# A change to a kernel

A Trainium2 kernel in raw Bass. Each change is traced through the code before it is run; then its result is given, and at the end why.

## The inputs

From the reference program:

~~~python
D_MODEL = 1024
BATCH = 1
SEQ = 256
DEPTH = 2
GDN_HEADS = 4
GDN_DK = 128
GDN_DV = 128
CONV_WIDTH = 4
GDN_CHUNK = 64
ATT_HEADS = 4
ATT_DH = 128
IDX_HEADS = 4
IDX_DH = 64
TOPK_MAX = 256
Q_BLOCK = 128
GLA_HEADS = 4
GLA_DK = D_MODEL // 2 // GLA_HEADS
GLA_DV = D_MODEL // GLA_HEADS
GLA_RANK = 16
GLA_TAU = 16.0
GLA_CHUNK = 64
N_GROUPS = 4
EXPERTS_PER_GROUP = 8
N_EXPERTS = N_GROUPS * EXPERTS_PER_GROUP
TOP_K_EXPERTS = 2
D_EXPERT = 512
MOE_BLOCK = 128
ROPE_THETA = 10000.0
EPS = 1e-6
GDN_QK = GDN_HEADS * GDN_DK
GDN_V = GDN_HEADS * GDN_DV
ATT_W = ATT_HEADS * ATT_DH
EVEN_SPLITS = [GDN_QK, GDN_QK, GDN_V, GDN_V, GDN_HEADS, GDN_HEADS,
               ATT_W, ATT_W, ATT_W, IDX_HEADS * IDX_DH, IDX_DH, IDX_HEADS]
EVEN_IN = int(sum(EVEN_SPLITS))
EVEN_MIX = GDN_V + ATT_W
ODD_SPLITS = [GLA_HEADS * GLA_DK, GLA_HEADS * GLA_DK, GLA_HEADS * GLA_DV,
              GLA_HEADS * GLA_DV, GLA_RANK]
ODD_IN = int(sum(ODD_SPLITS))
ODD_MIX = GLA_HEADS * GLA_DV
def setup_inputs(seed=0):
    out = dict(first_inputs(seed))
    for name, value in second_inputs(seed + 1).items():
        if name != "x":
            out[name + "_2"] = value
    return out
def setup_inputs(seed=0):
    import zlib
    import numpy as np
    out = dict(_drawn_inputs(seed))
    spreads = {}
    factors = {'norm_mix': 2.814,
     'gdn_dt_bias': 8.0,
     'gdn_out_norm': 6.363,
     'gla_b_gate2': 3.718,
     'gla_out_norm': 8.0,
     'router_group_b': 8.0,
     'router_exp_b': 5.638,
     'b_gate_2': 8.0,
     'b_forget_2': 64.0,
     'mla_q_norm_2': 8.0,
     'mla_kv_norm_2': 8.0,
     'conv_b_2': 5.904,
     'conv_ln_g_2': 7.117,
     'conv_ln_b_2': 8.0,
     'b_router_group_2': 8.0,
     'b_router_expert_2': 7.271}
    for name, (base, spread) in spreads.items():
        noise = np.random.default_rng([zlib.crc32(name.encode()), seed]).standard_normal(out[name].shape)
        drawn = base * np.exp(spread * noise) if base else spread * noise
        out[name] = jnp.asarray(drawn.astype(out[name].dtype))
    for name, factor in factors.items():
        out[name] = (out[name] * factor).astype(out[name].dtype)
    return out
~~~

## The kernel

This version passes the check below. Parts that the changes do not touch are left out, as marked.

~~~python
from contextlib import ExitStack
import concourse.bass as bass
import concourse.mybir as mybir
import numpy as np
ALU = mybir.AluOpType
ACT = mybir.ActivationFunctionType
F32 = mybir.dt.float32
I32 = mybir.dt.int32
U32 = mybir.dt.uint32
AX = mybir.AxisListType
P = 128
D = 1024
KD = D // P
S = 256
NT = S // P
# ... lines 16 to 28 left out
TAKEN = -3.3e38
OFF = -1.0e30
ADA = 6 * D // 512
# ... lines 32 to 38 stand in the diff
    upper = i[:, None] <= i[None, :]
    keys, q = np.arange(S), np.arange(S)
    causal = np.where(keys[None, :] <= q[:, None], 0.0, NEG)
# ... lines 42 to 52 left out
    inv = np.zeros((P, 3))
    inv[:, 0] = np.tile(fa, 2)
    inv[:, 1] = np.tile(fi, 4)
    inv[64:96, 2] = np.tile(fm, 2)
# ... lines 57 to 59 left out
    c = {
        "ident": np.eye(P),
# ... lines 62 to 121 left out
class Engine:
# ... lines 123 to 128 left out
    def skip(self, name, n=1):
        base, k = self.seen.setdefault(name, (0, 0))
        self.seen[name] = (base, k + n)
    def due(self, name, n=1):
        if self.loops:
            assert name in self.loops[-1][0] or n == 0, f"{name} in a loop"
        self.skip(name, n)
        return self.value(name)
# ... lines 137 to 147 left out
            base, n = saved[name]
            self.seen[name] = (base, n + passes * k)
# ... lines 150 to 156 stand in the diff
mats_ready scales_ready tri_ready tri_read kv_ready kv_read
state_ready wstate_ready vnew_ready dstate_ready scan_out scan_read
# ... lines 159 to 167 left out
def build(nc, a, vec_at, vec_w, out):
    ctx = ExitStack()
    with ctx:
        slab_words = NR * SLOT + vec_w + 2 * KD * S + 2 * S + 18517
        slab = ctx.enter_context(nc.sbuf_tensor("slab", [P, slab_words], F32))
        psum = ctx.enter_context(nc.psum_tensor("psum", [P, 8, 512], F32))
        sems = {n: ctx.enter_context(nc.semaphore(n)) for n in SIGNALS}
# ... lines 175 to 191 left out
        XO = VEC + vec_w
        xT = view(XO, KD, S)
        HO = XO + KD * S
        hT = view(HO, KD, S)
# ... lines 196 to 199 left out
        def v(name, *dims):
            at, n = vec_at[name]
            return view(VEC + at, *(dims or (n,)))
        ident, ones = v("ident"), v("ones")
        small = v("small")
        EPS6, EPS5, ONE, LQ, ZERO = (small[:, j:j + 1] for j in range(5))
# ... lines 206 to 214 left out
        def over(ap, *dims):
            return ap.unsqueeze(1).broadcast_to([ap.shape[0], *dims, ap.shape[-1]])
        def along(ap, n):
            return ap.unsqueeze(len(ap.shape)).broadcast_to([*ap.shape, n])
        mm = nc.tensor.matmul
        V, A, G = nc.vector, nc.scalar, nc.gpsimd
# ... lines 221 to 297 left out
        def _(sp):
            early = max(sum(vec_at[n]) for n in EARLY)
            sp.dma_start(vec[:, 0:early], a["vec"][:, 0:early]).then_inc(sems["inputs_in"], 16)
            sp.dma_start(xT, a["xT"].rearrange("(k p) n -> p k n", p=P)).then_inc(sems["inputs_in"], 16)
            at = [0, 0, [None] * NR]
            def fill(f, free):
# ... lines 304 to 306 left out
                for dst, src in f(s):
                    sp.dma_start(dst, src).then_inc(sems[f"slot{s}"], 16)
# ... lines 309 to 314 left out
            def experts(l, kind, pass_fills, free):
# ... lines 316 to 318 left out
                with sp.Fori(1, passes) as i:
                    for j, f in enumerate(pass_fills(l, i)):
                        s = (at[0] + j) % NR
                        sp.wait_ge(sems["unit_done"], (i - 1) * units + (first + free[j]))
                        for dst, src in f(s):
                            sp.dma_start(dst, src).then_inc(sems[f"slot{s}"], 16)
# ... lines 325 to 340 left out
            for n in range(2):
                sp.wait_ge(sems["norm_ready"], (norms - 1) * KD + half * (n + 1))
                sp.dma_start(out[half * P * n:half * P * n + half * P, :].rearrange("(k p) n -> p k n", p=P),
                             xT[:, half * n:half * n + half, :]).then_inc(sems["stored"], 16)
            sp.wait_ge(sems["stored"], 32)
        PER = AO
        modc = view(PER, 48)
        coef = view(PER + 48, KD)
# ... lines 349 to 352 left out
        rstd = view(PER + 288, 2, S)
# ... lines 354 to 363 left out
        class Units:
# ... lines 365 to 371 left out
            def bank(self):
# ... lines 373 to 377 left out
        def pe_features(u, s, src, c0, first=None):
            b = u.bank()
            for j in range(2):
                for k in range(KD):
                    if first is not None and j == 0:
                        q = first
                        q.e.wait_ge(sems["norm_ready"], q.due("norm_ready"))
                    ins = mm(psum[:, b, S * j:S * j + S], sl(s, KD)[:, k, c0 + P * j:c0 + P * j + P], src[:, k, :],
                             start=(k == 0), stop=(k == KD - 1), skip_group_check=True)
            ins.then_inc(sems["unit_done"], 1)
        def pe_tokens(u, s, src, c0, n, tile, k=KD):
            b = u.bank()
            accumulate(psum[:, b, 0:n], [(src[:, i, P * tile:P * tile + P], sl(s, k)[:, i, c0:c0 + n])
                                         for i in range(k)]).then_inc(sems["unit_done"], 1)
        def act_unit(q, b, dst, func=ACT.Copy, n=512, shape=None, **kw):
# ... lines 393 to 396 left out
            return A.activation(dst, src, func, **kw).then_inc(sems["lin_read"], 1)
        NSQ = view(A0 + 3200, KD, S)
        def act_squares(q, dst, wait=True):
            for b in range(KD // 2):
                if wait:
                    q.e.wait_ge(sems["x_ready"], q.due("x_ready"))
# ... lines 403 to 428 stand in the diff
                q.e.wait_ge(sems["scaled_ready"], q.due("scaled_ready"))
                A.activation(dst[:, k, :], dst[:, k, :], ACT.Identity, bias=shift[:, k:k + 1]).then_inc(sems["norm_ready"], 1)
        def pe_ada_rows(q, bank):
            s = slot(q)
            for r in range(KD // 4):
                for g in range(4):
                    k = 4 * r + g
                    ins = mm(psum[32 * g:32 * g + 32, bank, :], silc[:, k:k + 1].broadcast_to([P, 32]), sl(s, KD)[:, k, :],
                             start=(r == 0), stop=(r == KD // 4 - 1), skip_group_check=True)
            ins.then_inc(sems["unit_done"], 1)
        def pe_ada_columns(q, j, bank):
            q.e.wait_ge(sems["ada_copied"], q.due("ada_copied"))
            for n in range(4):
                ins = mm(psum[:, bank, n:n + 1], ada_rows[:, j % 2, P * n:P * n + P], v("quarters"), start=True, stop=True)
            ins.then_inc(sems["ada_columns"], 1)
        def act_ada_rows(q, j, bank):
            q.e.wait_ge(sems["unit_done"], q.due("unit_done"))
            A.activation(ada_rows[:, j % 2, :], psum[:, bank, :], ACT.Copy).then_inc(sems["ada_copied"], 1)
        def act_ada_columns(q, j, bank):
            q.e.wait_ge(sems["ada_columns"], q.due("ada_columns"))
            A.activation(mod_raw[:, j // ADA, 4 * (j % ADA):4 * (j % ADA) + 4], psum[:, bank, 0:4], ACT.Copy)\
# ... lines 450 to 478 left out
            V.tensor_tensor(modc[:, first:last], mod_raw[:, l, first:last], v(f"ada_b{l}")[:, first:last], ALU.add).then_inc(sems["dve_step"], 1)
            q.e.wait_ge(sems["dve_step"], q.due("dve_step"))
        def dve_coef(q, half, gain):
            V.scalar_tensor_tensor(out=coef, in0=modc[:, 24 * half + 8:24 * half + 16], scalar=1.0, in1=gain,
                                   op0=ALU.add, op1=ALU.mult).then_inc(sems["dve_step"], 1)
            q.e.wait_ge(sems["dve_step"], q.due("dve_step"))
# ... lines 485 to 506 left out
                ins.then_inc(sems["x_ready"], 1)
            q.e.wait_ge(sems["x_ready"], q.due("x_ready", 4))
        class Attention:
# ... lines 510 to 524 left out
                                       op0=ALU.mult, op1=op).then_inc(sems["dve_step"], 1)
                q.e.wait_ge(sems["dve_step"], q.due("dve_step"))
                V.tensor_reduce(self.nmax[:, t, :], lg, AX.X, ALU.max, negate=True).then_inc(sems["max_ready"], 1)
            def act_exp(self, q, t):
                q.e.wait_ge(sems["max_ready"], q.due("max_ready"))
                for j in range(H):
                    ins = A.activation(self.lg[:, t, j, :], self.lg[:, t, j, :], ACT.Exp,
                                       bias=self.nmax[:, t, j:j + 1], accum_out=self.sums[:, t, j:j + 1])
                ins.then_inc(sems["exp_ready"], 1)
            def dve_probs(self, q, t):
                q.e.wait_ge(sems["exp_ready"], q.due("exp_ready"))
                V.reciprocal(self.sums[:, t, :], self.sums[:, t, :]).then_inc(sems["dve_step"], 1)
                q.e.wait_ge(sems["dve_step"], q.due("dve_step"))
# ... lines 538 to 550 left out
            def pe_values(self, q, v_of, out_of):
                q.e.wait_ge(sems["turned_read"], q.due("turned_read"))
                for j in range(H):
                    h = self.order[j]
                    o = out_of(h)
                    mm(o, v_of(h, 0), self.pT[:, j, 0:2, :].rearrange("p a b -> p (a b)"), start=True, stop=False,
                       skip_group_check=True)
# ... lines 558 to 579 left out
        def dve_tables(q):
            inv = v("inv")
            V.tensor_copy(tab_f, tab_pos).then_inc(sems["dve_step"], 1)
            q.e.wait_ge(sems["dve_step"], q.due("dve_step"))
            for j, pos in ((0, 0), (1, 0), (2, 1)):
                V.tensor_scalar(tab_r, tab_f[:, pos, :], inv[:, j:j + 1], None, ALU.mult).then_inc(sems["dve_step"], 1)
                q.e.wait_ge(sems["dve_step"], q.due("dve_step"))
                V.tensor_scalar(tab_k, tab_r, 1.0 / TWO_PI, ROUND, ALU.mult, ALU.add).then_inc(sems["dve_step"], 1)
                q.e.wait_ge(sems["dve_step"], q.due("dve_step"))
                V.tensor_scalar(tab_k, tab_k, ROUND, None, ALU.subtract).then_inc(sems["dve_step"], 1)
                q.e.wait_ge(sems["dve_step"], q.due("dve_step"))
                V.scalar_tensor_tensor(out=tab_r, in0=tab_k, scalar=-C1, in1=tab_r, op0=ALU.mult, op1=ALU.add).then_inc(sems["dve_step"], 1)
                q.e.wait_ge(sems["dve_step"], q.due("dve_step"))
                V.scalar_tensor_tensor(out=tab_r, in0=tab_k, scalar=-C2, in1=tab_r, op0=ALU.mult, op1=ALU.add).then_inc(sems["dve_step"], 1)
                q.e.wait_ge(sems["dve_step"], q.due("dve_step"))
                V.tensor_scalar(tab_arg[:, j, 0, :], tab_r, PI, -PI, ALU.min, ALU.max)
                V.tensor_scalar(tab_r, tab_r, np.pi / 2, None, ALU.add).then_inc(sems["dve_step"], 1)
                q.e.wait_ge(sems["dve_step"], q.due("dve_step"))
                V.tensor_scalar(tab_k, tab_r, PI, -TWO_PI, ALU.is_gt, ALU.mult).then_inc(sems["dve_step"], 1)
                q.e.wait_ge(sems["dve_step"], q.due("dve_step"))
                V.tensor_tensor(tab_r, tab_r, tab_k, ALU.add).then_inc(sems["dve_step"], 1)
                q.e.wait_ge(sems["dve_step"], q.due("dve_step"))
                ins = V.tensor_scalar(tab_arg[:, j, 1, :], tab_r, PI, -PI, ALU.min, ALU.max)
                if j < 2:
                    ins.then_inc(sems["dve_step"], 1)
                    q.e.wait_ge(sems["dve_step"], q.due("dve_step"))
# ... lines 606 to 680 left out
                    ins.then_inc(sems["dve_step"], 1)
                    q.e.wait_ge(sems["dve_step"], q.due("dve_step"))
# ... lines 683 to 704 left out
                V.tensor_tensor(x, x, over(c, n), ALU.mult).then_inc(sems["dve_step"], 1)
                q.e.wait_ge(sems["dve_step"], q.due("dve_step"))
                ins = V.tensor_tensor(x, x, t1[:, 0:n, :], ALU.add)
                if n > 1:
                    ins.then_inc(sems["dve_step"], 1)
                    q.e.wait_ge(sems["dve_step"], q.due("dve_step"))
# ... lines 711 to 730 left out
                    V.tensor_scalar(score, relu[:, n, :], w, None, ALU.mult).then_inc(sems["dve_step"], 1)
                    q.e.wait_ge(sems["dve_step"], q.due("dve_step"))
                else:
                    V.scalar_tensor_tensor(out=score, in0=relu[:, n, :], scalar=w, in1=score,
                                           op0=ALU.mult, op1=ALU.add).then_inc(sems["dve_step"], 1)
                    q.e.wait_ge(sems["dve_step"], q.due("dve_step"))
# ... lines 737 to 742 left out
                V.max(best, work).then_inc(sems["dve_step"], 1)
                q.e.wait_ge(sems["dve_step"], q.due("dve_step"))
                V.match_replace(work, best, work, TAKEN).then_inc(sems["dve_step"], 1)
                q.e.wait_ge(sems["dve_step"], q.due("dve_step"))
            V.tensor_scalar(keep[:, t, :], work, (NEG + TAKEN) / 2, OFF, ALU.is_gt, ALU.mult).then_inc(sems["dve_step"], 1)
            q.e.wait_ge(sems["dve_step"], q.due("dve_step"))
# ... lines 749 to 775 left out
                dve_keep(q, t).then_inc(sems["dve_step"], 1)
                q.e.wait_ge(sems["dve_step"], q.due("dve_step"))
# ... lines 778 to 803 left out
        def act_delta_norm(q):
            A.activation(nsq, cv[:, 0:8, :], ACT.Square).then_inc(sems["sq_ready"], 1)
        def pe_delta_norm(q):
            q.e.wait_ge(sems["sq_ready"], q.due("sq_ready"))
            for j in range(4):
                ins = mm(psum[:, 4 + j, :], ones, nsq[:, 2 * j:2 * j + 2, :].rearrange("p a b -> p (a b)"), start=True, stop=True)
            ins.then_inc(sems["sum_ready"], 1)
        def act_delta_norm2(q):
            q.e.wait_ge(sems["sum_ready"], q.due("sum_ready"))
            A.activation(nsq, banks(4, 4, 2 * H, S), ACT.Ln, bias=EPS6).then_inc(sems["norms_read"], 1)
            q.e.wait_ge(sems["norms_read"], q.due("norms_read"))
            A.activation(nsq[:, 0:H, :], nsq[:, 0:H, :], ACT.Exp, scale=-0.5, bias=LQ)
            A.activation(nsq[:, H:, :], nsq[:, H:, :], ACT.Exp, scale=-0.5, bias=ZERO).then_inc(sems["rstd_ready"], 1)
        def dve_gates(q):
            q.e.wait_ge(sems["lin_read"], q.due("lin_read", 9))
            V.tensor_copy(beta.rearrange("p (t h) -> p t h", t=NT), s12[:, :, 4:8])
            V.tensor_tensor(g1.rearrange("p (t h) -> p t h", t=NT), s12[:, :, 8:12], over(v("dt_bias"), NT), ALU.add).then_inc(sems["dve_step"], 1)
            q.e.wait_ge(sems["dve_step"], q.due("dve_step"))
            V.scalar_tensor_tensor(out=g2, in0=g1, scalar=-1.0, in1=g1, op0=ALU.mult, op1=ALU.max).then_inc(sems["dve_step"], 1)
            q.e.wait_ge(sems["dve_step"], q.due("dve_step"))
# ... lines 824 to 833 left out
            V.tensor_tensor(g1, g1, g3, ALU.add).then_inc(sems["dve_step"], 1)
            q.e.wait_ge(sems["dve_step"], q.due("dve_step"))
# ... lines 836 to 849 left out
        def dve_decay2(q):
            q.e.wait_ge(sems["cums_ready"], q.due("cums_ready"))
            V.tensor_copy(lN, psum[:, 6, TH:2 * TH])
            V.tensor_copy(cN, psum[:, 6, 0:TH]).then_inc(sems["dve_step"], 1)
            q.e.wait_ge(sems["dve_step"], q.due("dve_step"))
# ... lines 855 to 860 left out
            V.tensor_tensor(lN, lN, cN, ALU.subtract).then_inc(sems["decay_pre"], 1)
# ... lines 862 to 868 left out
        def dve_qk(q):
            q.e.wait_ge(sems["conv_silu"], q.due("conv_silu"))
            q.e.wait_ge(sems["rstd_ready"], q.due("rstd_ready"))
# ... lines 872 to 976 left out
        def dve_inverse(q):
# ... lines 978 to 982 left out
            V.tensor_tensor(Lt, b02, blk, ALU.mult).then_inc(sems["dve_step"], 1)
            q.e.wait_ge(sems["dve_step"], q.due("dve_step"))
            V.tensor_tensor(decN, decN, blk, ALU.mult)
            V.tensor_tensor(Pt, over(ident, TH), Lt, ALU.subtract).then_inc(sems["tri_read"], 1)
# ... lines 987 to 1005 left out
            V.tensor_tensor(kv, kv, wide, ALU.subtract).then_inc(sems["tri_read"], 1)
# ... lines 1007 to 1010 left out
        def pe_delta_scan(q):
            q.e.wait_ge(sems["state_ready"], q.due("state_ready"))
            for c in range(NCH):
# ... lines 1014 to 1022 left out
                for h in range(H):
                    o = banks(4, 2, H, S)[:, h, CH * c:CH * c + CH]
                    mm(o, Sst[:, h, :], cv[:, h, CH * c:CH * c + CH], start=True, stop=False, skip_group_check=True)
                    ins = mm(o, vnew[:, h, :], decT[:, t * H + h, CH * par:CH * par + CH], start=False, stop=True,
                             skip_group_check=True)
# ... lines 1028 to 1036 left out
        def dve_delta_scan(q):
# ... lines 1038 to 1040 left out
            for c in range(NCH):
# ... lines 1042 to 1044 left out
                V.tensor_tensor(vnew[r], kv[r, t * H:t * H + H, P:2 * P],
                                psum[r, 0, :].rearrange("p (a b) -> p a b", a=H), ALU.subtract).then_inc(sems["vnew_ready"], 1)
# ... lines 1047 to 1054 left out
            q.skip("dstate_ready")
            q.skip("scan_out")
            q.skip("state_ready", NCH - 1)
        def act_delta_out(q):
            q.e.wait_ge(sems["scan_out"], q.due("scan_out", NCH))
            A.activation(osq[:, 0:H, :], banks(4, 2, H, S), ACT.Square, scale=P ** -0.5).then_inc(sems["sq_ready"], 1)
            act_root_table(q)
            act_root(q, osq[:, H:, :], banks(2, 2, H, S))
        def pe_delta_out(q):
            q.e.wait_ge(sems["sq_ready"], q.due("sq_ready"))
            for j in range(2):
                ins = mm(psum[:, 2 + j, :], ones, osq[:, 2 * j:2 * j + 2, :].rearrange("p a b -> p (a b)"), start=True, stop=True)
            ins.then_inc(sems["moment_ready"], 1)
        def dve_delta_out(q):
            q.e.wait_ge(sems["root_ready"], q.due("root_ready"))
            q.skip("moment_ready")
            V.reciprocal(osq[:, H:, :], osq[:, H:, :]).then_inc(sems["dve_step"], 1)
            q.e.wait_ge(sems["dve_step"], q.due("dve_step"))
            V.tensor_tensor(mix[:, 0:H, :], banks(4, 2, H, S), osq[:, H:, :], ALU.mult).then_inc(sems["dve_step"], 1)
            q.e.wait_ge(sems["dve_step"], q.due("dve_step"))
            V.scalar_tensor_tensor(out=mix[:, 0:H, :], in0=mix[:, 0:H, :], scalar=v("gdn_norm"), in1=zs,
                                   op0=ALU.mult, op1=ALU.mult).then_inc(sems["mix_ready"], 1)
        EVEN_OUT = (7, 6, 0, 1)
        def pe_even(q):
            pe_even_in(q)
            pe_rope(q)
            pe_sparse(q)
            q.e.wait_ge(sems["attn_read"], q.due("attn_read"))
            pe_qk(q)
            pe_inverse(q)
            pe_delta_scan(q)
            pe_delta_out(q)
            pe_out(q, mix, range(H, KD), range(H), EVEN_OUT)
        def act_even(q):
# ... lines 1089 to 1094 left out
            q.skip("unit_done", 4)
        def dve_even(q):
            q.e.wait_ge(sems["constants_in"], q.due("constants_in", 16))
            q.skip("unit_done", 17 + sum(ADA_STEPS))
# ... lines 1099 to 1124 left out
        def pe_gla_in(q):
            u = Units(q)
            s = slot(q)
            for k in range(KD):
                q.e.wait_ge(sems["norm_ready"], q.due("norm_ready"))
# ... lines 1130 to 1170 left out
        def dve_gla_gates(q):
# ... lines 1172 to 1175 left out
            ins.then_inc(sems["dve_step"], 1)
            q.e.wait_ge(sems["dve_step"], q.due("dve_step"))
            V.scalar_tensor_tensor(out=eq, in0=la, scalar=-1.0, in1=la, op0=ALU.mult, op1=ALU.max).then_inc(sems["gexp_pre"], 1)
            q.e.wait_ge(sems["gexp_ready"], q.due("gexp_ready"))
            V.scalar_tensor_tensor(out=ek, in0=la, scalar=0.0, in1=eq, op0=ALU.min, op1=ALU.subtract).then_inc(sems["dve_step"], 1)
            q.e.wait_ge(sems["dve_step"], q.due("dve_step"))
            for h in range(H):
                ins = V.tensor_tensor_scan(la[:, h, :], v("run"), ek[:, h, :], 0.0, ALU.mult, ALU.add)
            ins.then_inc(sems["dve_step"], 1)
            q.e.wait_ge(sems["dve_step"], q.due("dve_step"))
# ... lines 1186 to 1188 left out
            V.tensor_tensor(eq.rearrange("p h (c i) -> p (h c) i", i=CH), c, along(mid, CH), ALU.subtract).then_inc(sems["dve_step"], 1)
            q.e.wait_ge(sems["dve_step"], q.due("dve_step"))
            V.tensor_tensor(ed.rearrange("p h (c i) -> p (h c) i", i=CH), c, along(last, CH), ALU.subtract)
            V.tensor_scalar(eq, eq, cut, -cut, ALU.min, ALU.max).then_inc(sems["dve_step"], 1)
            q.e.wait_ge(sems["dve_step"], q.due("dve_step"))
            V.tensor_copy(ebl, last).then_inc(sems["gscan_ready"], 1)
        def act_gla_gates(q):
# ... lines 1196 to 1198 left out
            A.activation(eq, eq, ACT.Ln, bias=ONE).then_inc(sems["gexp_ready"], 1)
# ... lines 1200 to 1234 left out
        def pe_gla_scan(q):
            q.e.wait_ge(sems["att_read"], q.due("att_read"))
            outs = banks(4, 4, 2 * H, S)
            for c in range(NCH):
# ... lines 1239 to 1245 left out
                for h in range(H):
                    for i in range(2):
                        o = outs[:, 2 * h + i, CH * c:CH * c + CH]
                        mm(o, gS[:, h, P * i:P * i + P], eb[:, h, CH * c:CH * c + CH], start=True, stop=False, skip_group_check=True)
                        ins = mm(o, gv[:, t, S * h + P * i:S * h + P * i + P], att[:, par, t * H + h, :], start=False, stop=True,
                                 skip_group_check=True)
# ... lines 1252 to 1264 left out
        def act_gla_out(q):
            act_gla_fill(q, 0)
            q.e.wait_ge(sems["scan_out"], q.due("scan_out", NCH))
            A.activation(gsq, banks(4, 4, 2 * H, S), ACT.Square, scale=S ** -0.5).then_inc(sems["sq_ready"], 1)
# ... lines 1269 to 1274 left out
        def pe_gla_out(q):
            q.e.wait_ge(sems["sq_ready"], q.due("sq_ready"))
            for h in range(H):
                ins = accumulate(banks(2, 2, H, S)[:, h, :], [(ones, gsq[:, 2 * h + i, :]) for i in range(2)])
            ins.then_inc(sems["moment_ready"], 1)
            for n in range(NCH + 1, 2 * H):
                pe_gla_fill(q, n)
        def dve_gla_out(q):
            q.e.wait_ge(sems["root_ready"], q.due("root_ready"))
            q.skip("moment_ready")
            V.reciprocal(eq, eq).then_inc(sems["dve_step"], 1)
            q.e.wait_ge(sems["dve_step"], q.due("dve_step"))
# ... lines 1287 to 1290 left out
            V.tensor_tensor(m[:, :, 1, :], o[:, :, 1, :], eq, ALU.mult).then_inc(sems["dve_step"], 1)
# ... lines 1292 to 1300 left out
        def pe_gla(q):
            pe_gla_in(q)
            pe_gla_att(q)
            pe_gla_scan(q)
            pe_gla_out(q)
            q.e.wait_ge(sems["mix_ready"], q.due("mix_ready"))
            pe_out(q, gmix, range(H), range(H, KD), GLA_OUT)
            q.e.wait_ge(sems["fill_read"], q.due("fill_read", 2))
# ... lines 1309 to 1464 left out
        def pe_pair(q, kind, pair, first, last):
# ... lines 1466 to 1499 left out
            for half in range(2):
                for f in range(fc):
                    for e in range(2):
                        row = f if kind == 1 else 2 * e + f
                        ins = mm(psum[CAP * e:CAP * e + CAP, 2 + half, :], hidT[:, f, CAP * e:CAP * e + CAP],
                                 sl(down[e], 4)[:, row, 512 * half:512 * half + 512], start=(f == 0), stop=(f == fc - 1),
                                 skip_group_check=True)
# ... lines 1507 to 1627 left out
        def pool_over(pool, m, w1, w3, w2, fc):
            pool.wait_ge(sems["place_ready"], 2 * (m + 1))
            with pool.If(pool.value_load(flags[0:1, m:m + 1]) > CAP):
                with pool.Fori(0, E) as e:
                    for f in range(fc):
# ... lines 1633 to 1636 left out
                        pool.dma_start(over_w2, w2[e, P * f:P * f + P, :]).then_inc(over_sem(m, "loaded"), 16)
# ... lines 1638 to 1685 left out
        stat = rstd
# ... lines 1687 to 1694 left out
        ysq = view(MA0, KD, S)
        gts = view(MA0 + 4608, 4, 4, S)
        ys = hT
        def w2(n, l, *dims):
            return v(f"{n}{l}", *dims)
        def pe_mix2_in(q, l):
# ... lines 1701 to 1718 left out
            q.e.wait_ge(sems["sq_ready"], q.due("sq_ready"))
            accumulate(psum[:, 7, 0:S], [(ones, mla_sq[:, k, :]) for k in range(2)])
            mm(psum[:, 7, S:2 * S], ones, mla_sq[:, 2, :], start=True, stop=True).then_inc(sems["sum_ready"], 1)
# ... lines 1722 to 1749 left out
        def act_mix2_in(q):
# ... lines 1751 to 1756 left out
            A.activation(mla_sq[:, 2, :], psum[:, 3, 0:S], ACT.Square).then_inc(sems["sq_ready"], 1)
# ... lines 1758 to 1763 left out
            q.e.wait_ge(sems["sum_ready"], q.due("sum_ready"))
            A.activation(stat[:, 0, :], psum[:, 7, 0:S], ACT.Ln, bias=EPS5, scale=1.0 / 256)
            A.activation(stat[:, 1, :], psum[:, 7, S:2 * S], ACT.Ln, bias=EPS5, scale=1.0 / 128).then_inc(sems["act_step"], 1)
            q.e.wait_ge(sems["act_step"], q.due("act_step"))
            A.activation(stat, stat, ACT.Exp, scale=-0.5, bias=ZERO).then_inc(sems["rstd_ready"], 1)
# ... lines 1769 to 1799 left out
        def act_fill(q, l, n, bank):
            q.e.wait_ge(sems["unit_done"], q.due("unit_done", n))
            b = w2("b_gate_2", l)
            for i in range(n):
                dc, j = q.filled // 4, q.filled % 4
                ins = A.activation(gts[:, dc, j, :], psum[:, bank, S * i:S * i + S], ACT.Identity,
                                   bias=b[:, j * KD + dc:j * KD + dc + 1])
# ... lines 1807 to 1816 left out
        def dve_mla_norm(q, l):
            q.e.wait_ge(sems["rstd_ready"], q.due("rstd_ready"))
            g = w2("q_norm_2", l)
            for k in range(2):
                V.scalar_tensor_tensor(out=cq[:, k, :], in0=cq[:, k, :], scalar=g[:, k:k + 1], in1=stat[:, 0, :],
                                       op0=ALU.mult, op1=ALU.mult)
            V.scalar_tensor_tensor(out=ckv, in0=ckv, scalar=w2("kv_norm_2", l), in1=stat[:, 1, :],
                                   op0=ALU.mult, op1=ALU.mult).then_inc(sems["mla_norm"], 1)
        def dve_conv2(q, l):
# ... lines 1826 to 1829 left out
            w, b = w2("conv2_", l, 2, CONV2), w2("conv_b_2", l)
# ... lines 1831 to 1841 left out
            ins.then_inc(sems["conv_done"], 1)
        def pe_sums(q, src, sq, n, bank):
# ... lines 1844 to 1849 stand in the diff
            q.e.wait_ge(sems["dve_step"], q.due("dve_step"))
            V.tensor_tensor(lnt, stat[:, 0, :], stat[:, 0, :], ALU.mult).then_inc(sems["dve_step"], 1)
            q.e.wait_ge(sems["dve_step"], q.due("dve_step"))
            V.tensor_tensor(stat[:, 1, :], squares, lnt, ALU.subtract).then_inc(sems["var_ready"], 1)
        def act_deviation(q):
            q.e.wait_ge(sems["var_ready"], q.due("var_ready"))
            A.activation(stat[:, 1, :], stat[:, 1, :], ACT.Sqrt, bias=EPS5).then_inc(sems["root_ready"], 1)
        def dve_centre(q, x, n):
            V.tensor_tensor(x, x, over(stat[:, 0, :], n), ALU.subtract).then_inc(sems["dve_step"], 1)
            q.e.wait_ge(sems["dve_step"], q.due("dve_step"))
            q.e.wait_ge(sems["root_ready"], q.due("root_ready"))
# ... lines 1861 to 1875 stand in the diff
                for j in range(2):
                    ins = mm(psum[0:96, 4 + 2 * n + j, :], v("rot_m")[0:96, 0:96],
# ... lines 1878 to 1890 left out
        def dve_rotate(q):
            q.e.wait_ge(sems["rot_ready"], q.due("rot_ready"))
            for n, x in enumerate((qm, km)):
                V.tensor_tensor(mt[0:96, n], banks(4 + 2 * n, 2, H, S)[0:96], over(sinM[0:96], H), ALU.mult)
                V.tensor_tensor(x[0:96], x[0:96], over(cosM[0:96], H), ALU.mult).then_inc(sems["dve_step"], 1)
# ... lines 1896 to 1941 left out
        def dve_sb(q):
            q.e.wait_ge(sems["sb_pre"], q.due("sb_pre"))
            z = banks(0, 4, H, 512)[:, :, 0:3 * P]
            V.scalar_tensor_tensor(out=sz, in0=z, scalar=CH ** -0.5, in1=over(v("strict"), H), op0=ALU.mult, op1=ALU.add).then_inc(sems["dve_step"], 1)
# ... lines 1946 to 1951 left out
        def act_sb(q, l):
# ... lines 1953 to 1955 left out
            A.activation(sl_, sl_, ACT.Ln, bias=ONE).then_inc(sems["sb_exp"], 1)
# ... lines 1957 to 1961 left out
        def dve_forget(q, l):
            q.e.wait_ge(sems["lin_read"], q.due("lin_read", 3))
            V.tensor_tensor(lf, lf, over(w2("b_forget_2", l), NT), ALU.add).then_inc(sems["dve_step"], 1)
            q.e.wait_ge(sems["dve_step"], q.due("dve_step"))
            V.scalar_tensor_tensor(out=lfa, in0=lf, scalar=-1.0, in1=lf, op0=ALU.mult, op1=ALU.max).then_inc(sems["fox_pre"], 1)
        def dve_forget2(q):
            q.e.wait_ge(sems["fox_exp"], q.due("fox_exp"))
            V.scalar_tensor_tensor(out=lfb, in0=lf, scalar=0.0, in1=lfa, op0=ALU.min, op1=ALU.subtract).then_inc(sems["fox_gate"], 1)
        def act_forget(q):
# ... lines 1971 to 1973 left out
            A.activation(lfa, lfa, ACT.Ln, bias=ONE).then_inc(sems["fox_exp"], 1)
# ... lines 1975 to 1996 left out
        def dve_fox(q):
# ... lines 1998 to 2000 left out
            for t in range(NT):
                q.e.wait_ge(sems["logits_ready"], q.due("logits_ready"))
                x = fox.lg[:, t]
                V.scalar_tensor_tensor(out=x, in0=banks(2 * t, 2, H, S), scalar=fox.scale, in1=crow,
                                       op0=ALU.mult, op1=ALU.subtract).then_inc(sems["dve_step"], 1)
                q.e.wait_ge(sems["dve_step"], q.due("dve_step"))
                V.tensor_tensor(x, x, over(v("causal", NT, S)[:, t, :], H), ALU.add).then_inc(sems["dve_step"], 1)
# ... lines 2008 to 2037 left out
        def act_merge(q, l):
# ... lines 2039 to 2043 left out
            for j in range(4):
                for n in range(4):
# ... lines 2046 to 2049 left out
                    ins = A.activation(gts[:, j, n, :], psum[:, (2 * j + n // 2) % 4, S * (n % 2):S * (n % 2) + S], ACT.Sigmoid,
                                       bias=b[:, n * KD + 4 + j:n * KD + 5 + j])
# ... lines 2052 to 2055 left out
        def dve_merge(q):
            q.skip("lin_read", 11)
            q.skip("unit_done", 16)
            for half in range(2):
                if half == 1:
                    q.skip("unit_done", 8)
# ... lines 2062 to 2070 left out
            for b in range(4):
                q.e.wait_ge(sems["unit_done"], q.due("unit_done"))
                x = xT[:, 2 * b:2 * b + 2, :]
# ... lines 2074 to 2076 left out
        def pe_mix2(q, l):
            q.filled = q.unread = 0
            pe_mix2_in(q, l)
            pe_mla(q)
# ... lines 2081 to 2087 stand in the diff
            act_forget(q)
            q.e.wait_ge(sems["conv_done"], q.due("conv_done"))
            A.activation(cysq, cy, ACT.Square, scale=(2 * P) ** -0.5).then_inc(sems["sq_ready"], 1)
# ... lines 2091 to 2093 left out
            g, b = w2("conv_ln_g_2", l), w2("conv_ln_b_2", l)
            for k in range(2):
                ins = A.activation(ys[:, 4 + k, :], cy[:, k, :], ACT.Silu, scale=g[:, k:k + 1], bias=b[:, k:k + 1])
            ins.then_inc(sems["branch_read"], 1)
            act_sb(q, l)
            act_attention(q, l, fox, 3, "fox")
# ... lines 2100 to 2106 stand in the diff
            dve_conv2(q, l)
            dve_mla_norm(q, l)
            dve_forget(q, l)
            dve_rotate(q)
            dve_mla(q)
            dve_forget2(q)
# ... lines 2113 to 2119 stand in the diff
            q.slot = q.ada = q.ada_read = 0
# ... lines 2121 to 2141 stand in the diff
            q.ada, q.ada_bank = 0, None
            for j, n in enumerate(("positions", "positions_2")):
                act.dma_start(tab_pos[:, j, :], a[n].broadcast_to([P, S])).then_inc(sems["inputs_in"], 16)
# ... lines 2145 to 2174 stand in the diff
            q = Engine(dve)
            q.e.wait_ge(sems["inputs_in"], q.due("inputs_in", 64))
            dve_tables(q)
# ... lines 2178 to 2188 stand in the diff
                    q.e.wait_ge(sems["dve_step"], q.due("dve_step"))
                    dve_even(q)
# ... lines 2191 to 2205 stand in the diff
                pool_over(pool, l, a["exp_w1"][l], a["exp_w3"][l], a["exp_w2"][l], 4)
            for l in range(2):
# ... lines 2208 to 2210 left out
def kernel(**inputs):
# ... lines 2212 to 2214 left out
    packed = {n: packed[n] for n in EARLY + tuple(n for n in packed if n not in EARLY)}
# ... lines 2216 to 2220 left out
    arrays["xT"] = np.ascontiguousarray(np.asarray(inputs["x"])[0].T)
# ... lines 2222 to 2225 left out
    out = nc.dram_tensor("out", (D, S), F32, kind="ExternalOutput").ap()
# ... lines 2227 to 2229 left out
~~~

## The check

Each version is built for the chip and then run in the instruction-level simulator with its race detector on. The run must end, and the outputs must be finite and agree with the reference within bounds. A version can fail by a data race, a semaphore race, a deadlock, NaN or inf, wrong values, a read of memory that it has not written, or a refusal by the build. The simulator fills memory that was never written with NaN and refuses most reads of bytes that still belong to an earlier tile.

## Change 1, to the kernel above

~~~diff
--- before.py
+++ after.py
@@ -32,7 +32,7 @@
 ADA_FIRST = 2 * D // 512
 QA, KA, VA, ZA, BA, QB, KB, VB, QI, KI, WI = 0, 512, 1024, 1536, 2048, 2056, 2568, 3080, 3592, 3848, 3912
 MIX2 = dict(cq=0, ckv=256, kr=384, sbq=416, sbv=928, conv=1184, fxq=1696, fxv=2208, ff=2464, gate=2468)
-EARLY = ("ones", "small", "quarters", "inv", "c", "norm_mix0", "ada_b0")
+EARLY = ("ident", "ones", "small", "quarters", "inv", "c", "norm_mix0", "ada_b0")
 def constant_columns():
     i = np.arange(P)
     same = (i[:, None] // CH) == (i[None, :] // CH)
@@ -150,7 +150,7 @@
 SIGNALS = """
 dve_step act_step pe_step pool_step
 inputs_in constants_in moment_ready glr_ready x_ready scaled_ready unit_done lin_read silu_c ada_copied ada_columns ada_read
-sq_ready sum_ready rstd_ready norm_ready root_ready var_ready
+sq_ready sum_ready rstd_ready norm_ready root_ready var_ready column_ready spread_ready
 table_arg table_ready conv_done conv_silu rot_ready rope_ready dots_ready relu_ready keep_ready
 logits_ready max_ready exp_ready probs_ready turned turned_read attn_ready attn_read
 norms_read gates_ready gate_pre cums_ready cums_read decay_pre decay_ready qk_ready qkn_ready
@@ -403,26 +403,39 @@
                 c = slice(2 * b, 2 * b + 2)
                 A.activation(dst[:, c, :], xT[:, c, :], ACT.Square, scale=D ** -0.5).then_inc(sems["sq_ready"], 1)
             act_root_table(q)
+        rcol, mcol, tcol = (rstd[:, 0, 8 * j:8 * j + NT] for j in range(3))
         def pe_square_sum(q, sq, bank, mean=False):
             for k in range(KD):
                 if k % 2 == 0:
                     q.e.wait_ge(sems["sq_ready"], q.due("sq_ready"))
-                if mean:
-                    mm(psum[:, bank + 1, 0:S], ones, xT[:, k, :], start=(k == 0), stop=(k == KD - 1), skip_group_check=True)
-                ins = mm(psum[:, bank, 0:S], ones, sq[:, k, :], start=(k == 0), stop=(k == KD - 1), skip_group_check=True)
+                for t in range(NT):
+                    c = slice(P * t, P * t + P)
+                    if mean:
+                        mm(psum[:, bank, NT + t:NT + t + 1], xT[:, k, c], ones[:, 0:1],
+                           start=(k + t == 0), stop=(k == KD - 1), skip_group_check=True)
+                    ins = mm(psum[:, bank, t:t + 1], sq[:, k, c], ones[:, 0:1],
+                             start=(k + t == 0 and not mean), stop=(k == KD - 1), skip_group_check=True)
             ins.then_inc(sems["moment_ready"], 1)
+        def pe_spread(q, col, bank):
+            for t in range(NT):
+                ins = mm(psum[:, bank, P * t:P * t + P], col[:, t:t + 1].broadcast_to([P, P]), ident, start=True, stop=True)
+            ins.then_inc(sems["spread_ready"], 1)
+        def pe_rstd(q, bank):
+            q.e.wait_ge(sems["column_ready"], q.due("column_ready"))
+            pe_spread(q, rcol, bank)
         def act_root_table(q):
             A.activation(ROOT, ONE, ACT.Sqrt)
         def act_root(q, dst, src):
             q.e.wait_ge(sems["moment_ready"], q.due("moment_ready"))
             A.activation(dst, src, ACT.Sqrt, bias=EPS6).then_inc(sems["root_ready"], 1)
-        def dve_norm(q, gain, dst, done):
+        def dve_rstd(q):
             q.e.wait_ge(sems["root_ready"], q.due("root_ready"))
             q.skip("moment_ready")
-            V.reciprocal(rstd[:, 0, :], rstd[:, 0, :]).then_inc(sems["dve_step"], 1)
-            q.e.wait_ge(sems["dve_step"], q.due("dve_step"))
+            V.reciprocal(rcol, rcol).then_inc(sems["column_ready"], 1)
+        def dve_norm(q, gain, dst, bank, done):
+            q.e.wait_ge(sems["spread_ready"], q.due("spread_ready"))
             for k in range(KD):
-                V.scalar_tensor_tensor(out=dst[:, k, :], in0=xT[:, k, :], scalar=gain[:, k:k + 1], in1=rstd[:, 0, :],
+                V.scalar_tensor_tensor(out=dst[:, k, :], in0=xT[:, k, :], scalar=gain[:, k:k + 1], in1=psum[:, bank, 0:S],
                                        op0=ALU.mult, op1=ALU.mult).then_inc(sems[done], 1)
         def act_shift(q, dst, shift):
             for k in range(KD):
@@ -1844,6 +1857,7 @@
             q.e.wait_ge(sems["sq_ready"], q.due("sq_ready"))
             accumulate(psum[:, bank, S:2 * S], [(ones, src[:, k, :]) for k in range(n)])
             accumulate(psum[:, bank, 0:S], [(ones, sq[:, k, :]) for k in range(n)]).then_inc(sems["moment_ready"], 1)
+            q.skip("var_ready")
         def dve_variance(q, n, total, squares):
             q.e.wait_ge(sems["moment_ready"], q.due("moment_ready"))
             V.tensor_scalar(stat[:, 0, :], total, 1.0 / (n * P), None, ALU.mult).then_inc(sems["dve_step"], 1)
@@ -1861,15 +1875,29 @@
             V.reciprocal(stat[:, 1, :], stat[:, 1, :]).then_inc(sems["dve_step"], 1)
             q.e.wait_ge(sems["dve_step"], q.due("dve_step"))
             return V.tensor_tensor(x, x, over(stat[:, 1, :], n), ALU.mult)
+        def pe_moments(q, bank):
+            pe_square_sum(q, ysq, bank, True)
+            q.e.wait_ge(sems["var_ready"], q.due("var_ready"))
+            pe_spread(q, mcol, bank)
+            pe_rstd(q, bank - 1)
+        def act_column_root(q):
+            q.e.wait_ge(sems["var_ready"], q.due("var_ready"))
+            A.activation(rcol, rcol, ACT.Sqrt, bias=EPS5).then_inc(sems["root_ready"], 1)
         def dve_ln(q, g, bank):
-            dve_variance(q, KD, psum[:, bank + 1, 0:S], psum[:, bank, 0:S])
-            V.tensor_tensor(xT, xT, over(stat[:, 0, :], KD), ALU.subtract).then_inc(sems["dve_step"], 1)
-            q.e.wait_ge(sems["dve_step"], q.due("dve_step"))
+            q.e.wait_ge(sems["moment_ready"], q.due("moment_ready"))
+            V.tensor_scalar(mcol, psum[:, bank, NT:2 * NT], 1.0 / D, None, ALU.mult).then_inc(sems["dve_step"], 1)
+            q.e.wait_ge(sems["dve_step"], q.due("dve_step"))
+            V.tensor_tensor(tcol, mcol, mcol, ALU.mult).then_inc(sems["dve_step"], 1)
+            q.e.wait_ge(sems["dve_step"], q.due("dve_step"))
+            V.tensor_tensor(rcol, psum[:, bank, 0:NT], tcol, ALU.subtract).then_inc(sems["var_ready"], 1)
             q.e.wait_ge(sems["root_ready"], q.due("root_ready"))
-            V.reciprocal(stat[:, 1, :], stat[:, 1, :]).then_inc(sems["dve_step"], 1)
-            q.e.wait_ge(sems["dve_step"], q.due("dve_step"))
+            V.reciprocal(rcol, rcol).then_inc(sems["column_ready"], 1)
+            q.e.wait_ge(sems["spread_ready"], q.due("spread_ready"))
+            V.tensor_tensor(xT, xT, over(psum[:, bank, 0:S], KD), ALU.subtract).then_inc(sems["dve_step"], 1)
+            q.e.wait_ge(sems["dve_step"], q.due("dve_step"))
+            q.e.wait_ge(sems["spread_ready"], q.due("spread_ready"))
             for k in range(KD):
-                V.scalar_tensor_tensor(out=xT[:, k, :], in0=xT[:, k, :], scalar=g[:, k:k + 1], in1=stat[:, 1, :],
+                V.scalar_tensor_tensor(out=xT[:, k, :], in0=xT[:, k, :], scalar=g[:, k:k + 1], in1=psum[:, bank - 1, 0:S],
                                        op0=ALU.mult, op1=ALU.mult).then_inc(sems["scaled_ready"], 1)
         def pe_mla_rotate(q):
             for n, x in enumerate((qm, km)):
@@ -2081,7 +2109,7 @@
             pe_sb(q)
             pe_fox(q)
             pe_merge(q)
-            pe_square_sum(q, ysq, 6, True)
+            pe_moments(q, 7)
         def act_mix2(q, l):
             q.filled = 0
             act_mix2_in(q)
@@ -2100,7 +2128,7 @@
             act_fills(q, l, "fox_values")
             act_merge(q, l)
             act_squares(q, ysq)
-            act_deviation(q)
+            act_column_root(q)
             act_shift(q, xT, w2("ln1_b_2", l))
         def dve_mix2(q, l):
             q.skip("unit_done", 16)
@@ -2113,7 +2141,8 @@
             dve_sb(q)
             dve_fox(q)
             dve_merge(q)
-            dve_ln(q, w2("ln1_g_2", l), 6)
+            dve_ln(q, w2("ln1_g_2", l), 7)
+        MIX_SUM, FFN_SUM, FINAL_SUM = (7, 3), 6, 3
         @block.tensor
         def _(pe):
             q = Engine(pe)
@@ -2121,21 +2150,22 @@
             q.ada_bank = None
             q.e.wait_ge(sems["inputs_in"], q.due("inputs_in", 64))
             for l in range(2):
-                pe_square_sum(q, NSQ, 0 if l > 0 else 7)
+                pe_square_sum(q, NSQ, MIX_SUM[l])
                 if l == 0:
                     q.e.wait_ge(sems["silu_c"], q.due("silu_c"))
                     pe_ada(q, ADA_FIRST, 0)
                     pe_ada_end(q)
-                    pe_even(q)
-                else:
-                    pe_gla(q)
-                pe_square_sum(q, NSQ, 7)
+                pe_rstd(q, MIX_SUM[l])
+                (pe_even, pe_gla)[l](q)
+                pe_square_sum(q, NSQ, FFN_SUM)
+                pe_rstd(q, FFN_SUM)
                 pe_moe(q, l, hT, 1)
-            pe_square_sum(q, NSQ, 0)
+            pe_square_sum(q, NSQ, FINAL_SUM)
+            pe_rstd(q, FINAL_SUM)
             for l in range(2):
                 pe_mix2(q, l)
                 pe_moe(q, 2 + l, xT, 2)
-                pe_square_sum(q, ysq, 0, True)
+                pe_moments(q, 3)
         @block.scalar
         def _(act):
             q = Engine(act)
@@ -2145,30 +2175,30 @@
             q.e.wait_ge(sems["inputs_in"], q.due("inputs_in", 64))
             A.activation(silc, v("c"), ACT.Silu).then_inc(sems["silu_c"], 1)
             act_squares(q, NSQ, False)
-            act_root(q, rstd[:, 0, :], psum[:, 7, 0:S])
+            act_root(q, rcol, psum[:, MIX_SUM[0], 0:NT])
             act_tables(q)
             act_ada(q, ADA_FIRST, 0)
             act_ada_end(q)
             for l in range(2):
                 if l > 0:
                     act_squares(q, NSQ)
-                    act_root(q, rstd[:, 0, :], psum[:, 0, 0:S])
+                    act_root(q, rcol, psum[:, MIX_SUM[1], 0:NT])
                 act_shift(q, hT, modc[:, 0:8])
                 if l == 0:
                     act_even(q)
                 else:
                     act_gla(q)
                 act_squares(q, NSQ)
-                act_root(q, rstd[:, 0, :], psum[:, 7, 0:S])
+                act_root(q, rcol, psum[:, FFN_SUM, 0:NT])
                 act_shift(q, hT, modc[:, 24:32])
                 act_moe(q, l, 1)
             act_squares(q, NSQ)
-            act_root(q, rstd[:, 0, :], psum[:, 0, 0:S])
+            act_root(q, rcol, psum[:, FINAL_SUM, 0:NT])
             for l in range(2):
                 act_mix2(q, l)
                 act_moe(q, 2 + l, 2)
                 act_squares(q, ysq)
-                act_deviation(q)
+                act_column_root(q)
                 act_shift(q, xT, w2("ln2_b_2", l))
         @block.vector
         def _(dve):
@@ -2178,11 +2208,14 @@
             q.skip("unit_done", ADA_FIRST)
             for l in range(2):
                 if l == 0:
+                    dve_rstd(q)
                     dve_ada(q, 0, ADA_FIRST, 0, 16)
                 else:
                     dve_ada(q, 1, ADA, 0, 48)
                 dve_coef(q, 0, v(f"norm_mix{l}"))
-                dve_norm(q, coef, hT, "scaled_ready")
+                if l > 0:
+                    dve_rstd(q)
+                dve_norm(q, coef, hT, MIX_SUM[l], "scaled_ready")
                 if l == 0:
                     q.e.wait_ge(sems["table_ready"], q.due("table_ready"))
                     V.memset(pre[:, :, 0:3], 0.0).then_inc(sems["dve_step"], 1)
@@ -2191,15 +2224,17 @@
                 else:
                     dve_gla(q)
                 dve_coef(q, 1, v(f"norm_ffn{l}"))
-                dve_norm(q, coef, hT, "scaled_ready")
+                dve_rstd(q)
+                dve_norm(q, coef, hT, FFN_SUM, "scaled_ready")
                 dve_moe(q, l, 1)
                 dve_moe_add(q, 1)
-            dve_norm(q, v("final"), xT, "norm_ready")
+            dve_rstd(q)
+            dve_norm(q, v("final"), xT, FINAL_SUM, "norm_ready")
             for l in range(2):
                 dve_mix2(q, l)
                 dve_moe(q, 2 + l, 2)
                 dve_moe_add(q, 2)
-                dve_ln(q, w2("ln2_g_2", l), 0)
+                dve_ln(q, w2("ln2_g_2", l), 3)
         @block.gpsimd
         def _(pool):
             for l in range(2):
~~~

### Trace

1. Hunks in order.
   - `EARLY` gains "ident".
   - `SIGNALS` gains `column_ready` and `spread_ready`.
   - `rcol`, `mcol`, `tcol` are columns 0:2, 8:10 and 16:18 of `rstd[:, 0]`.
   - `pe_square_sum` writes columns 0:2 (and 2:4 with `mean`) of one bank. `pe_spread` and `pe_rstd` broadcast a column into 256 columns of a bank.
   - `dve_norm` is split into `dve_rstd` and a part that reads PSUM.
   - `pe_sums` skips `var_ready`.
   - `pe_moments`, `act_column_root` and `dve_ln` are new or rewritten.
   - The mix2 sum keeps banks 7 and 6, now with 7 for sums and mean.
   - Bank constants: `MIX_SUM` (7, 3), `FFN_SUM` 6 (was 7), `FINAL_SUM` 3 (was 0), ln2 3 (was 0 and 1).
   - The PE, ACT and DVE programs call these.

2. `ident` before first read. The early DMA covers `vec[:, 0:early]`, with `early = max(sum(vec_at[n]) for n in EARLY)`, and `packed` places the EARLY names first. PE waits `inputs_in` for 64 before its loop. The identity is therefore present at the first spread.

3. Shapes of the new matmuls. The sum uses lhsT `sq[:, k, c]` of [128,128] and rhs `ones[:, 0:1]`, giving [128,1] with one token per partition. The spread has lhsT[k,m] = col[k] and rhs identity, so out[m,n] = col[n]. Tokens 0..127 land in columns 0:128 and tokens 128..255 in 128:256. `act_squares` scales by D^-0.5, so the column is already the mean square. The values are right.

4. Does the single `start` lose a partial sum? Without mean, k=0, t=0 starts and clears the bank's bits; k=0, t=1 has start False and finds its bit clear, so it overwrites. At k=1 and k=7 both columns accumulate. With mean, the first start is on column 2; columns 0, 3 and 1 then overwrite. This is the idiom the Trainium skill's PSUM page allows: first_mm only on the first matmul in the bank, with disjoint columns. The suspicion closes.

5. Spread flags: t=1 with `start=True` clears bits but not data, so columns 0:128 stay intact. It follows `column_ready`, which follows `root_ready`, so ACT has read the sum columns. In `pe_moments` the mean spread waits `var_ready`, raised after DVE has read bank columns 0:4.

6. Counts. Each `dve_rstd` gives one `column_ready`, each `pe_rstd` one `spread_ready`, each `dve_norm` waits one. `pe_moments` raises `spread_ready` twice and `dve_ln` waits twice. `var_ready`: `dve_variance` raises one per mix2, skipped by PE in `pe_sums`; ACT waits it in the retained `act_deviation`. Each `dve_ln` raises one, waited by both PE and ACT. These agree.

7. Deadlock at l=0? DVE runs `dve_rstd` before `dve_ada`. It needs `root_ready` from ACT, which needs `moment_ready`, which PE raises before `pe_ada`. PE's `pe_rstd` comes after `pe_ada_end`. No cycle shows. In `dve_ln` the order var_ready, root_ready, column_ready, spread is also acyclic.

8. Operand legality: `dve_norm` has `xT` in SBUF and one PSUM tensor; `dve_ln` subtracts one broadcast PSUM tensor. The VectorE limit of one PSUM tensor input holds.

9. Bank freedom for the sums. Within `pe_square_sum` the only guard before k=0 is one `sq_ready`. `act_squares` does `wait_ge(x_ready, due)` once per b and squares chunks 2b, 2b+1. So `sq_ready` for b=0 implies only the first `x_ready`. DVE may still be processing residual blocks b=1, 2 and 3.

10. After `pe_even`, the residual banks are `EVEN_OUT = (7, 6, 0, 1)`, four banks of 512 columns for four blocks of two chunks. The old FFN sum used bank 7, the first in this tuple. That is consistent with k=0 being allowed once block 0 was read. The new `FFN_SUM` is 6, the second.

11. Can something else order it? The residual add's body is left out apart from `ins.then_inc(sems["x_ready"], 1)` and the following DVE wait for 4 of `x_ready`; that wait holds DVE, not PE. Run by hand: DVE adds bank 7 into block 0, x_ready +1; DVE starts block 1 reading bank 6; ACT squares block 0, sq_ready +1; PE passes the wait at k=0 and writes `psum[:, 6, 0:1]` with start True. DVE's bank 6 read is covered by x_ready +2, whose consequence, the second `sq_ready`, PE waits for only at k=2. Eight writes (k=0 and 1, t=0 and 1, plus their successors) need not follow it; exactly, four matmuls precede that second wait.

12. Correction of the count in step 11: two k times two t is four matmuls, all unordered against block 1's read. PE's own `pe_out` comes earlier in its program but says nothing of when DVE reads. The column written, 0 or 1, lies inside the 512 that DVE reads, and the Trainium skill also treats PE writing a bank and quadrant while VectorE reads it as a collision.

13. Could bank 6 be the one read at b=0? The old version wrote bank 7 at that same point, and the four banks are distinct, so bank 7 had to be the block freed by the first `x_ready`. Bank 6 then belongs to a later block. Only an omitted body that reads all banks before its first `x_ready` would change this; the printed increment inside the loop suggests otherwise.

14. Remaining places. The mix2 sum previously wrote banks 6 and 7 at k=0; now 7 only, with 6 written after `column_ready`, so it is no tighter. After moe, bank 3 replaces 0; bank 3 carries down outputs of `pe_pair`, whose readers are in left-out lines. Unit banks read against live spreads are also decided by left-out lines.

15. Weighing: arithmetic, flags, operands and counts hold. The forecast is an unordered pair on PSUM bank 6 in layer 0: PE's first FFN square sums against DVE's residual read of `EVEN_OUT[1]`. It would be met before any output comparison.

Verdict before the run: it fails with a data race (chance of passing: 22 in 100).

### Result

The version failed with a data race.

~~~text
PsumBankConflict: PSUM bank conflict (core 0): PE WRITE(psum) and the earlier DVE READ(psum) both use PSUM bank 6, partitions 0-31, and nothing orders them: the earlier instruction is DVE instruction #259 and engine PE is only synchronized with DVE instructions through #257.
Prior Instruction I-7354 : DVE TensorScalarPtr out=[dt.float32@slab_set+30816:[[53173, 128], [1, 256]]] in=[dt.float32@psum_set+3328:[[4096, 128], [1, 256]], dt.float32@slab_set+34675:[[53173, 128], [1, 1]], dt.float32@slab_set+30816:[[53173, 128], [1, 256]]] op0=AluOpType.mult reverse0=False op1=AluOpType.add reverse1=False apply_transpose=False is_tensor_scalar_addr=False is_scalar_tensor_tensor=True is_tensor_tensor_scan=False negate_second_output=False  update:S[x_ready]++1
Current Instruction I-1600 :  PE Matmult wait:S[sq_ready]>=7 out=[dt.float32@psum_set+3072:[[4096, 128], [1, 1]]] in=[dt.float32@slab_set+24704:[[53173, 128], [1, 1]], dt.float32@slab_set+38656:[[53173, 128], [1, 128]]] start_tensor_calc=True stop_tensor_calc=False tile_size=(128, 128) tile_position=(0, 0) 
~~~

## Trying a fix

Step 11 found it: I-1600, after `sq_ready` 7, starts FFN sums in bank 6, offset 3072, while I-7354 reads 3328 there. Sums need their former banks 7 and 0; spreads may keep 6 and 3 after `column_ready`. Bank 3 is likely exposed similarly, so it is mended too.

~~~diff
--- before.py
+++ after.py
@@ -1876,6 +1876,6 @@
             q.e.wait_ge(sems["dve_step"], q.due("dve_step"))
             return V.tensor_tensor(x, x, over(stat[:, 1, :], n), ALU.mult)
-        def pe_moments(q, bank):
-            pe_square_sum(q, ysq, bank, True)
+        def pe_moments(q, total, bank):
+            pe_square_sum(q, ysq, total, True)
             q.e.wait_ge(sems["var_ready"], q.due("var_ready"))
             pe_spread(q, mcol, bank)
@@ -1884,11 +1884,11 @@
             q.e.wait_ge(sems["var_ready"], q.due("var_ready"))
             A.activation(rcol, rcol, ACT.Sqrt, bias=EPS5).then_inc(sems["root_ready"], 1)
-        def dve_ln(q, g, bank):
+        def dve_ln(q, g, total, bank):
             q.e.wait_ge(sems["moment_ready"], q.due("moment_ready"))
-            V.tensor_scalar(mcol, psum[:, bank, NT:2 * NT], 1.0 / D, None, ALU.mult).then_inc(sems["dve_step"], 1)
+            V.tensor_scalar(mcol, psum[:, total, NT:2 * NT], 1.0 / D, None, ALU.mult).then_inc(sems["dve_step"], 1)
             q.e.wait_ge(sems["dve_step"], q.due("dve_step"))
             V.tensor_tensor(tcol, mcol, mcol, ALU.mult).then_inc(sems["dve_step"], 1)
             q.e.wait_ge(sems["dve_step"], q.due("dve_step"))
-            V.tensor_tensor(rcol, psum[:, bank, 0:NT], tcol, ALU.subtract).then_inc(sems["var_ready"], 1)
+            V.tensor_tensor(rcol, psum[:, total, 0:NT], tcol, ALU.subtract).then_inc(sems["var_ready"], 1)
             q.e.wait_ge(sems["root_ready"], q.due("root_ready"))
             V.reciprocal(rcol, rcol).then_inc(sems["column_ready"], 1)
@@ -2110,5 +2110,5 @@
             pe_fox(q)
             pe_merge(q)
-            pe_moments(q, 7)
+            pe_moments(q, 7, 7)
         def act_mix2(q, l):
             q.filled = 0
@@ -2142,6 +2142,7 @@
             dve_fox(q)
             dve_merge(q)
-            dve_ln(q, w2("ln1_g_2", l), 7)
-        MIX_SUM, FFN_SUM, FINAL_SUM = (7, 3), 6, 3
+            dve_ln(q, w2("ln1_g_2", l), 7, 7)
+        MIX_SUM, FFN_SUM, FINAL_SUM = (7, 0), 7, 0
+        MIX_SPREAD, FFN_SPREAD, FINAL_SPREAD = (7, 3), 6, 3
         @block.tensor
         def _(pe):
@@ -2156,15 +2157,15 @@
                     pe_ada(q, ADA_FIRST, 0)
                     pe_ada_end(q)
-                pe_rstd(q, MIX_SUM[l])
+                pe_rstd(q, MIX_SPREAD[l])
                 (pe_even, pe_gla)[l](q)
                 pe_square_sum(q, NSQ, FFN_SUM)
-                pe_rstd(q, FFN_SUM)
+                pe_rstd(q, FFN_SPREAD)
                 pe_moe(q, l, hT, 1)
             pe_square_sum(q, NSQ, FINAL_SUM)
-            pe_rstd(q, FINAL_SUM)
+            pe_rstd(q, FINAL_SPREAD)
             for l in range(2):
                 pe_mix2(q, l)
                 pe_moe(q, 2 + l, xT, 2)
-                pe_moments(q, 3)
+                pe_moments(q, 0, 3)
         @block.scalar
         def _(act):
@@ -2216,5 +2217,5 @@
                 if l > 0:
                     dve_rstd(q)
-                dve_norm(q, coef, hT, MIX_SUM[l], "scaled_ready")
+                dve_norm(q, coef, hT, MIX_SPREAD[l], "scaled_ready")
                 if l == 0:
                     q.e.wait_ge(sems["table_ready"], q.due("table_ready"))
@@ -2226,14 +2227,14 @@
                 dve_coef(q, 1, v(f"norm_ffn{l}"))
                 dve_rstd(q)
-                dve_norm(q, coef, hT, FFN_SUM, "scaled_ready")
+                dve_norm(q, coef, hT, FFN_SPREAD, "scaled_ready")
                 dve_moe(q, l, 1)
                 dve_moe_add(q, 1)
             dve_rstd(q)
-            dve_norm(q, v("final"), xT, FINAL_SUM, "norm_ready")
+            dve_norm(q, v("final"), xT, FINAL_SPREAD, "norm_ready")
             for l in range(2):
                 dve_mix2(q, l)
                 dve_moe(q, 2 + l, 2)
                 dve_moe_add(q, 2)
-                dve_ln(q, w2("ln2_g_2", l), 3)
+                dve_ln(q, w2("ln2_g_2", l), 0, 3)
         @block.gpsimd
         def _(pool):
~~~

The first sum matmul again touches only a bank that the passing kernel wrote at the same point. Each separate spread follows `column_ready`, hence every residual read, `sq_ready` and `root_ready`. No semaphore count changes. The remaining risk is a later PE write into bank 7, 6, 3 or 2 while DVE still reads a spread; the left-out bodies of `pe_moe`, `pe_gla_in` and `pe_mix2_in` decide that, and the first fault could have hidden it. Chance of passing: 72 in 100.

The patched version passed the check.

The run bears out that the first FFN sums are ordered after the earlier reads of bank 7; it was not run on a chip. The patch cures that race with real ordering and gives up one shared bank for sum and spread. That sums "need" bank 0 is unproven: it guesses at left-out readers of bank 3. "Each separate spread follows `column_ready`" is false for the mean spread, which follows `var_ready`.

## Why change 1 failed

The rule comes from the message and matches the PSUM page: two engines on one bank and quadrant must be ordered, whatever columns they touch. Bank 7, first in `EVEN_OUT`, protected the old sum: its readers finish before the first `x_ready`. Bank 6 is second, and its last read raises the second `x_ready`, while the wait before the new sum's first matmul covers only the first; the message shows this as PE synchronized through #257 and the read as #259. A chip would be harmed when the accesses overlap: the Trainium skill's PSUM page says a TensorE write against a VectorE read there raises `PSUM_COLLISION` and spoils reads.

The trace in hindsight. The forecast was right, and step 11 decided it, using step 9's chain. One false statement is in step 11, "Eight writes (k=0 and 1, t=0 and 1, plus their successors)"; two k times two t is four, as step 12 corrected. Steps 10, 11 and 13 inferred the body of the residual add, which is left out; the failing run and the pass with the FFN sums back in bank 7 bear the inference out. Step 6 rested on unprinted calls of `dve_variance` and `act_deviation`; the patched version keeps them, and the check found no fault there. Step 14 left the readers of bank 3 open. The patched version moves the sums out of that bank and keeps the spreads in it, so its pass does not settle whether sums there would have raced.

To carry over. When a PSUM accumulator moves to another bank, find which earlier reads and writes of that bank by other engines the accumulator's first wait really covers, especially where a semaphore is raised block by block and the banks are read in a listed order.
